# A change to a kernel

A Trainium2 kernel in raw Bass. Each change is traced through the code before it is run; then its result is given, and at the end why.

## The inputs

From the reference program:

~~~python
D_MODEL = 1024
BATCH = 1
SEQ = 128
DEPTH = 2
DEC_BATCH = 1
DEC_SEQ = 1024
PAST_LEN = 128
GRID_W = 64
N_MIXERS = 2
N_MLA = (DEPTH + 1) // 2
N_SSM = DEPTH // 2
N_MOD = 6
EPS = 1e-6
MLA_HEADS = 8
QK_NOPE = 128
QK_ROPE = 64
V_HEAD = 128
Q_LORA = 384
KV_LORA = 256
ROPE_THETA = 10000.0
ROPE_PAIRS_PER_AXIS = QK_ROPE // 4
Q_BLOCK = 128
ATTN_SCALE = (QK_NOPE + QK_ROPE) ** -0.5
D_INNER = 2 * D_MODEL
SSM_HEAD_DIM = 64
SSM_HEADS = D_INNER // SSM_HEAD_DIM
SSM_GROUPS = 4
D_STATE = 128
D_CONV = 3
CHUNK = 128
CONV_DIM = D_INNER + 2 * SSM_GROUPS * D_STATE
IN_PROJ_DIM = D_INNER + CONV_DIM + 2 * SSM_HEADS
N_EXPERTS = 16
D_FF_EXPERT = 1024
CAPACITY_FACTOR = 2
kernel_name = 'hybrid_mla_ssd_ecmoe_diffusion_step'
~~~

The reference program's inputs, by name, type and shape:

~~~text
x_prompt: float32 [1, 128, 1024]
x_sample: float32 [1, 1024, 1024]
cache_ckv: float32 [1, 1, 128, 256]
cache_krope: float32 [1, 1, 128, 64]
state_ssm: float32 [1, 1, 2, 32, 64, 128]
c: float32 [1, 1024]
c_ctx: float32 [1024]
w_mod: float32 [2, 1024, 6144]
b_mod: float32 [2, 6144]
norm1_g: float32 [2, 1024]
norm2_g: float32 [2, 1024]
final_norm_g: float32 [1024]
mla_w_dq: float32 [1, 1024, 384]
mla_q_norm_g: float32 [1, 384]
mla_w_uq: float32 [1, 384, 1536]
mla_w_dkv: float32 [1, 1024, 320]
mla_kv_norm_g: float32 [1, 256]
mla_w_ukv: float32 [1, 256, 2048]
mla_w_o: float32 [1, 1024, 1024]
ssm_w_in: float32 [1, 1024, 5184]
ssm_conv_w: float32 [1, 3072, 3]
ssm_conv_b: float32 [1, 3072]
ssm_dt_bias: float32 [1, 2, 32]
ssm_a_log: float32 [1, 2, 32]
ssm_d_skip: float32 [1, 32]
ssm_norm_g: float32 [1, 2048]
ssm_w_out: float32 [1, 2048, 1024]
moe_w_router: float32 [2, 1024, 16]
moe_w_gate: float32 [2, 16, 1024, 1024]
moe_w_up: float32 [2, 16, 1024, 1024]
moe_w_down: float32 [2, 16, 1024, 1024]
~~~

## The kernel

This version passes the check below. Parts that the changes do not touch are left out, as marked.

~~~python
from contextlib import ExitStack
import numpy as np
import concourse.bass as bass
from concourse import mybir
F32 = mybir.dt.float32
F32R = mybir.dt.float32r
U32 = mybir.dt.uint32
ACT = mybir.ActivationFunctionType
ALU = mybir.AluOpType
X = mybir.AxisListType.X
P = 128
D = 1024
KD = D // P
SEQ, DEC = 128, 1024
T = SEQ + DEC
NB = T // P
TILE = 384
NT = T // TILE
# ... lines 19 to 39 left out
NE = 16
# ... lines 41 to 62 left out
def exact_products(pe, out, left, right, first=True, last=True):
    (lh, ll), (rh, rl) = left, right
    pe.matmul(out, lh, rh, start=first, stop=False)
# ... lines 66 to 90 left out
class Modulation:
    R = 4
    ROWS, COLS = 7, 6
    def __init__(self, st, g, io, l, groups, ring=4, room=None):
        self.g, self.io, self.l, self.groups, self.R = g, io, l, groups, ring
# ... lines 96 to 110 left out
        PS, g = self.g.PS, self.g
# ... lines 112 to 120 left out
    def turn(self, pe, at):
        PS, g = self.g.PS, self.g
# ... lines 123 to 125 left out
        for m in range(4):
            last = pe.transpose(PS[:, self.COLS, P * m:P * m + P], self.row[:, P * m:P * m + P], g.ident[:])
# ... lines 128 to 134 left out
        PS, g, l = self.g.PS, self.g, self.l
# ... lines 136 to 156 left out
def start(nc, g, io, hT, room):
    with Stage(nc, "start") as st:
# ... lines 159 to 167 left out
        turned_s, cols, cond_ok = st.sem("turned_s"), st.sem("cols"), st.sem("cond_ok")
        x_in = [st.sem(f"x_in{i}") for i in range(3)]
        sq, ms, rt, rs, xn_ok = st.sem("sq"), st.sem("ms"), st.sem("rt"), st.sem("rs"), st.sem("xn_ok")
        turned, ev_a, ev_d = st.sem("turned"), st.sem("ev_a"), st.sem("ev_d")
        mod = Modulation(st, g, io, 0, [0, 1], room=room)
        PS = g.PS
        def out_cols(i, u):
            return bass.ds(i * 3 * P + u * P, P)
        with nc.Block(no_gpsimd_drain=True) as block:
# ... lines 177 to 180 left out
            def _(act):
# ... lines 182 to 193 left out
                act.wait_ge(cols, 6)
# ... lines 195 to 206 left out
                with act.Fori(0, 3) as i:
                    for u in range(3):
                        act.wait_ge(turned, 3 * i + u + 1)
# ... lines 210 to 215 left out
            def _(pool):
                pool.memset(g.ident[:], 0.0).then_inc(made, 1)
                pool.memset(g.ones[:], 1.0).then_inc(made, 1)
                pool.wait_ge(made, 2)
                pool.affine_select(out=g.ident[:], in_=g.ident[:], compare_op=ALU.not_equal, fill=1.0, base=0,
# ... lines 221 to 231 left out
            def _(pe):
                pe.wait_ge(small, 16 * 10)
                pe.wait_ge(made, 3)
                pe.transpose(PS[:, 1, 0:V_ALL], rows_b[:], g.ident[0:V_ALL, 0:V_ALL]).then_inc(turned_s, 1)
                pe.transpose(PS[:, 0, 0:96], rows_a[:], g.ident[0:96, 0:96]).then_inc(turned_s, 1)
                for j in range(3):
                    pe.transpose(PS[:, 2 + j, 0:MC], rows_c[:, j:3 * P:3], g.ident[0:MC, 0:MC]).then_inc(turned_s, 1)
                pe.wait_ge(cols, 6)
                pe.wait_ge(cond_ok, 2)
                mod.tensor(pe, 0)
                def turn_block(i, u):
# ... lines 243 to 245 left out
                    for k in range(KD):
                        last = pe.transpose(PS[:, 2 * u + k // 4, P * (k % 4):P * (k % 4) + P], xn[:, u, P * k:P * k + P], g.ident[:])
                    last.then_inc(turned, 1)
# ... lines 249 to 258 left out
            def _(dve):
                dve.memset(g.cond[:], 0.0).then_inc(cols, 1)
                dve.wait_ge(turned_s, 1)
                dve.tensor_copy(g.vcol[:], PS[:, 1, 0:V_ALL]).then_inc(cols, 1)
                dve.wait_ge(turned_s, 5)
                dve.tensor_copy(g.bcol[:], PS[:, 0, 0:96]).then_inc(cols, 1)
                for j in range(3):
                    dve.tensor_copy(g.convw[:, j, :], PS[:, 2 + j, 0:MC]).then_inc(cols, 1)
# ... lines 267 to 271 left out
                def scale_block(i, u):
                    dve.wait_ge(turned, 3 * i)
                    dve.tensor_scalar(xn[:, u], x[:, bass.ds(3 * i + u, 1), :].squeeze(1),
                                      rstd[:, bass.ds(3 * i + u, 1)], None, ALU.mult).then_inc(xn_ok, 1)
                def evacuate(i, u):
                    dve.wait_ge(turned, 3 * i + u + 1)
# ... lines 278 to 294 left out
def norm(nc, g, io, layer, which, hT=None, q=None):
    with Stage(nc, f"norm{layer}{which}") as st:
# ... lines 297 to 308 left out
        turned = st.sem("turned")
        ev_a = st.sem("ev_a")
        ev_d = st.sem("ev_d")
        PS = g.PS
# ... lines 313 to 340 left out
        with nc.Block(no_gpsimd_drain=True) as block:
# ... lines 342 to 360 left out
            def _(act):
# ... lines 362 to 369 left out
                with act.Fori(0, 3) as i:
                    for u in range(3):
                        act.wait_ge(turned, 3 * i + u + 1)
# ... lines 373 to 394 left out
            def _(dve):
# ... lines 396 to 403 left out
                with dve.Fori(0, 3) as i:
                    for u in range(3):
                        dve.wait_ge(turned, 3 * i)
# ... lines 407 to 410 left out
                    for u in range(3):
                        dve.wait_ge(turned, 3 * i + u + 1)
# ... lines 413 to 440 left out
            if split:
                @block.gpsimd
                def _(pool):
                    with pool.Fori(0, 3) as i:
                        for u in range(3):
                            cols = bass.ds(i * 3 * P + u * P, P)
                            pool.wait_ge(hi_ok, 3 * i + u + 1)
                            pool.tensor_tensor(hT[1][:, :, cols], hs[:, u], hT[0][:, :, cols].bitcast(F32),
                                               ALU.subtract).then_inc(lo_ok, 1)
            @block.tensor
            def _(pe):
# ... lines 452 to 455 left out
                with pe.Fori(0, 3) as i:
                    for u in range(3):
# ... lines 458 to 460 left out
                        for k in range(KD):
                            last = pe.transpose(PS[:, 2 * u + k // 4, P * (k % 4):P * (k % 4) + P],
                                                xn[:, u, P * k:P * k + P], g.ident[:])
                        last.then_inc(turned, 1)
# ... lines 465 to 475 left out
                if router:
                    pe.wait_ge(pr_ok, 1)
                    for b in range(1, NB):
                        lane, c = (0, P * (b - 1)) if b < 5 else (32, P * (b - 5))
                        last = pe.matmul(PS[lane:lane + 32, lane // 32, c:c + P], pr[:, b], g.ident[:], start=True, stop=True)
                        if b in (4, 8):
                            last.then_inc(pt, 1)
                    pe.transpose(PS[0:32, 2, 0:P], pr[:, 0], g.ident[:]).then_inc(pt, 1)
def mla_project(nc, g, io, hT, m):
    with Stage(nc, "proj") as st:
        w = st.sb("w", [P, KD, QR + KVR + 2 * ROPE])
        sqr = st.sb("sqr", [P, KQ + KKV, TILE])
        root = st.sb("root", [P, 2, TILE])
        rinv = st.sb("rinv", [P, 2, TILE])
        kc = st.sb("kc", [P, TILE])
        qf = st.sb("qf", [P, KQ, TILE])
# ... lines 492 to 503 left out
        PS = g.PS
        NM = KQ + KKV
        def cols(i):
            return bass.ds(i * TILE, TILE)
        def to_split(i):
# ... lines 509 to 511 left out
            c = cols(i)
# ... lines 513 to 515 left out
        with nc.Block(no_gpsimd_drain=True) as block:
# ... lines 517 to 536 left out
            def _(pe):
                pe.wait_ge(cache_in, 48)
                for r in range(KKV):
                    pe.transpose(PS[:, 0, P * r:P * r + P], cc[:, P * r:P * r + P], g.ident[:])
                pe.transpose(PS[:, 0, P * KKV:P * KKV + P], ckr[:], g.ident[:]).then_inc(tp, 1)
                pe.wait_ge(wq_in, 16)
                pe.wait_ge(cache_ok, 2)
                with pe.Fori(0, NT) as i:
                    def project(n):
                        if n == NM:
                            pe.wait_ge(k2_ok, i)
                        else:
                            pe.wait_ge(lat_ok, NM * i + n + 1)
                        for k in range(KD):
                            last = pe.matmul(PS[:, n, 0:TILE], w[:, k, P * n:P * n + P], hT[:, k, cols(i)],
                                             start=(k == 0), stop=(k == KD - 1))
                        last.then_inc(prod, 1)
                    def sum_up(j, n0, n1):
                        pe.wait_ge(sq, NM * i + n1)
                        for n in range(n0, n1):
                            last = pe.matmul(PS[:, 6 + j, 0:TILE], g.ones[:], sqr[:, n, :], start=(n == n0), stop=(n == n1 - 1))
                        last.then_inc(sums, 1)
                    for n in range(KQ):
                        project(n)
                    pe.wait_ge(w_in, 64)
                    project(KQ)
                    sum_up(0, 0, KQ)
                    for n in range(KQ + 1, NM + 1):
                        project(n)
                    sum_up(1, KQ, NM)
                    pe.wait_ge(kc_ok, i + 1)
                    pe.matmul(PS[:, NM, 0:TILE], g.fold[:], kc[:], start=True, stop=True).then_inc(fold, 1)
                pe.wait_ge(rt, 2 * NT)
                mod.tensor(pe, 0)
                pe.wait_ge(lat_ok, NM * NT + NM)
                pe.wait_ge(k2_ok, NT)
                for r in range(KKV):
                    pe.transpose(PS[:, 0, P * r:P * r + P], m.ckv[:, r, 0:P], g.ident[:])
                pe.transpose(PS[:, 0, P * KKV:P * KKV + ROPE], k2[0:ROPE, 0:P], g.ident[0:ROPE, 0:ROPE]).then_inc(tp, 1)
                mod.turn(pe, 0)
            @block.scalar
            def _(act):
# ... lines 579 to 584 left out
                with act.Fori(0, NT) as i:
                    act.wait_ge(sums, 2 * i)
                    def square(n):
                        act.wait_ge(prod, (NM + 1) * i + n + 1)
                        act.activation(sqr[:, n, :], PS[:, n, 0:TILE], ACT.Square).then_inc(sq, 1)
                    def take_root(j, width):
                        act.wait_ge(sums, 2 * i + j + 1)
                        act.activation(root[:, j, :], PS[:, 6 + j, 0:TILE], ACT.Sqrt, scale=1.0 / width,
# ... lines 593 to 604 left out
            def _(pool):
# ... lines 606 to 610 left out
                with pool.Fori(0, NT) as i:
                    rest(i, 3 * i + 2)
            @block.vector
            def _(dve):
# ... lines 615 to 619 left out
                with dve.Fori(0, NT) as i:
                    def latents(j, n0, n1):
# ... lines 622 to 624 left out
                        for n in range(n0, n1):
                            to = qf[:, n] if j == 0 else m.ckv[:, n - KQ, cols(i)]
                            dve.scalar_tensor_tensor(out=to, in0=PS[:, n, 0:TILE], scalar=g.vcol[:, V_QG + n:V_QG + n + 1],
# ... lines 628 to 632 left out
                    dve.tensor_tensor(kc[:], PS[:, NM, 0:TILE], m.rope[:, cols(i)], ALU.mult).then_inc(kc_ok, 1)
                    dve.wait_ge(fold, i + 1)
                    dve.tensor_copy(k2[:, cols(i)], PS[:, NM, 0:TILE]).then_inc(k2_ok, 1)
# ... lines 636 to 647 left out
def mla_heads(nc, g, io, m, early):
    with Stage(nc, "attn") as st:
# ... lines 650 to 675 left out
        PS = g.PS
# ... lines 677 to 685 left out
        def width_of(j):
            return P if j == 0 else TILE
        def tiles_of(j):
            return 1 if j == 0 else NT
# ... lines 690 to 695 left out
        def tiles(ap):
            return ap.rearrange("p (t n) -> p t n", t=NT)
        def both(pair, *at):
            return pair[0][(slice(None),) + at], pair[1][(slice(None),) + at]
        with nc.Block(no_gpsimd_drain=True) as block:
# ... lines 701 to 709 left out
            def _(pe):
                def query_tile(c0, bank, t, done):
                    for k in range(KQ):
                        last = exact_products(pe, PS[:, bank + t, 0:TILE], both(wq_pair, k, slice(c0, c0 + P)),
                                              both(m.q_pair, k, slice(TILE * t, TILE * t + TILE)), k == 0, k == KQ - 1)
                    if t == NT - 1:
# ... lines 716 to 728 left out
                def transposes(j, n):
                    bank, a0, a1 = groups(j)[n]
                    for a in range(a0, a1):
                        last = pe.transpose(PS[:, bank, P * (a - a0):P * (a - a0) + P], prob[:, j % 2, P * a:P * a + P], g.ident[:])
# ... lines 733 to 744 left out
                def body(h, more):
# ... lines 746 to 759 left out
                    for t in range(NT):
                        last = pe.matmul(PS[:, t, 0:TILE], g.fold[:], q2f[:, TILE * t:TILE * t + TILE], start=True, stop=True)
# ... lines 762 to 802 left out
                for n in range(2):
                    for t in range(NT):
# ... lines 805 to 807 left out
            def _(act):
# ... lines 809 to 827 left out
                def rounded_queries(h):
                    act.wait_ge(q_mm, h + 1)
                    act.copy(tiles(qT[0][:]), PS[:, 3:6, 0:TILE]).then_inc(q_hi, 1)
                rounded_weights(0)
                rounded_queries(0)
                def body(h, more):
# ... lines 834 to 838 left out
                    act.copy(tiles(q2[:]), PS[:, 0:NT, 0:TILE]).then_inc(q2_hi, 1)
# ... lines 840 to 858 left out
            def _(dve):
# ... lines 860 to 882 left out
                def rest_of_queries(h):
                    dve.wait_ge(q_hi, h + 1)
                    dve.tensor_tensor(tiles(qT[1][:]), PS[:, 3:6, 0:TILE], tiles(qT[0][:]).bitcast(F32),
                                      ALU.subtract).then_inc(q_ok, 1)
                def turned_queries(h):
                    dve.wait_ge(q2_mm, h + 1)
                    dve.tensor_tensor(tiles(q2f), PS[:, 0:NT, 0:TILE], tiles(m.rope[:]), ALU.mult).then_inc(q2f_ok, 1)
# ... lines 890 to 892 left out
                def body(h, more):
# ... lines 894 to 901 left out
                    dve.tensor_tensor(tiles(q2[low]), PS[low, 0:NT, 0:TILE], tiles(q2[low]).bitcast(F32),
# ... lines 903 to 948 left out
def project_out(nc, g, io, name, layer, kd, ks, w_dram, take, early):
    with Stage(nc, name) as st:
# ... lines 951 to 970 left out
        PS = g.PS
        with nc.Block(no_gpsimd_drain=True) as block:
# ... lines 973 to 992 left out
            def _(pe):
                pe.sem_inc(mm, 1)
                for j in range(2):
                    pe.wait_ge(gr_in, j + 1)
                    for k in range(KD):
                        last = pe.matmul(PS[:, 2 * j + k // 4, P * (k % 4):P * (k % 4) + P], t[:, j, P * k:P * k + P], g.ident[:],
# ... lines 999 to 1026 left out
            def _(act):
                first = [p for p in late if p in to_split]
                for p in first:
# ... lines 1030 to 1035 left out
                for p in late:
                    if p not in first:
# ... lines 1038 to 1088 left out
def mla_out(nc, g, io, m, early):
    def take(st, mm):
# ... lines 1091 to 1093 left out
        def scalar(act, n, u, b, grp):
            act.wait_ge(mm, n)
            cols = bass.ds(b * P, P) if grp else slice(0, P)
            act.copy(oc[:, u], m.oT[:, :, cols])
            act.copy(oc_hi[:, u], m.oT[:, :, cols]).then_inc(oc_hi_ok, 1)
# ... lines 1099 to 1118 left out
def choose(nc, g, io, layer, mw):
    with Stage(nc, f"topk{layer}") as st:
# ... lines 1121 to 1125 left out
        turned = st.sb("turned", [P, 2, 2, NE])
# ... lines 1127 to 1134 left out
        PS = g.PS
        mod = Modulation(st, g, io, layer + 1, [0, 1]) if layer + 1 < DEPTH else None
        with nc.Block(no_gpsimd_drain=True) as block:
# ... lines 1138 to 1150 left out
            def _(act):
# ... lines 1152 to 1155 left out
                for h in range(2):
                    act.copy(turned[:, h].rearrange("p b e -> p (b e)"), PS[:, 3 * h, 0:2 * NE]).then_inc(t_ok, 1)
            @block.vector
            def _(dve):
                def rounds(values, lanes, first, count, before):
                    steps = Steps(dve, chain, before=before)
                    for i in range(count):
                        best, found = (t[0:lanes, first + 8 * i:first + 8 * i + 8] for t in (vals, at))
# ... lines 1164 to 1201 left out
            def _(pe):
# ... lines 1203 to 1207 left out
                for h in range(2):
                    lanes = slice(32 * h, 32 * h + NE)
                    for j, t in enumerate((rows, vals)):
                        last = pe.transpose(PS[:, 3 * h, NE * j:NE * j + NE], t[lanes, 0:CAP_S], g.ident[lanes, lanes])
# ... lines 1212 to 1214 left out
                for h, order in ((0, g.ident), (1, flip)):
                    last = pe.matmul(PS[:, 1, 2 * NE * h:2 * NE * h + 2 * NE], order[:], turned[:, h].rearrange("p b e -> p (b e)"),
# ... lines 1217 to 1219 left out
                ident = g.ident[0:NE, 0:NE]
                pe.transpose(PS[:, 2, 0:NE], rows_p[:].rearrange("e k c -> e (k c)"), ident)
                pe.transpose(PS[:, 2, NE:2 * NE], vals_p[:].rearrange("e k c -> e (k c)"), ident).then_inc(tp, 1)
def experts(nc, g, io, layer, mw):
    with Stage(nc, f"moe{layer}") as st:
# ... lines 1225 to 1250 left out
        PS = g.PS
# ... lines 1252 to 1260 left out
        with nc.Block(no_gpsimd_drain=True) as block:
# ... lines 1262 to 1319 left out
            def _(pe):
                def tokens(e, up_read):
                    pe.wait_ge(xs_in, 16 * e + 16)
                    for k in range(KD):
                        last = pe.transpose(PS[:, 6 + k // 4, P * (k % 4):P * (k % 4) + P], x_s[:, P * k:P * k + P], g.ident[:])
# ... lines 1325 to 1328 left out
                    pe.transpose(PS[:, 3, 0:P], x_p[:], g.ident[:]).then_inc(x_mm, 1)
                pe.sem_inc(d_mm, 1)
                pe.wait_ge(g2_in, 3)
                for k in range(KD):
                    pe.matmul(PS[:, k // 4, P * (k % 4):P * (k % 4) + P], sg[:, k, 0:P], g.ident[:], start=True, stop=True)
                picks = hid_p[:].rearrange("p k u c -> p (k u c)")
                for i in range(2):
                    last = pe.matmul(PS[:, 2, P * i:P * i + P], picks[:, P * i:P * i + P], g.ident[:], start=True, stop=True)
# ... lines 1337 to 1464 left out
def ssm_gate_and_steps(nc, g, io, hT, q):
    with Stage(nc, "ssmz") as st:
# ... lines 1467 to 1488 left out
        PS = g.PS
# ... lines 1490 to 1500 left out
        with nc.Block(no_gpsimd_drain=True) as block:
# ... lines 1502 to 1524 left out
            def _(pe):
                pe.wait_ge(dt_lo, 1)
                for t in range(NT):
                    c = slice(TILE * t, TILE * t + TILE)
                    for k in range(KD):
                        both = wdt_both[:, k].rearrange("p a n -> p (a n)")
                        pe.matmul(PS[:, t, 0:TILE], both, h_hi[:, k, c], start=(k == 0), stop=False)
                        last = pe.matmul(PS[:, t, 0:TILE], both, h_lo[:, k, c], start=False, stop=(k == KD - 1))
# ... lines 1533 to 1561 left out
            def _(act):
# ... lines 1563 to 1571 left out
                for t in range(NT):
                    act.wait_ge(dtT_mm, t + 1)
                    act.copy(dtT[:, TILE * t:TILE * t + TILE], PS[:, t, 0:TILE]).then_inc(dtT_ok, 1)
# ... lines 1575 to 1597 left out
                    dve.tensor_tensor(w_lo[:, slot], w[:, slot], w_hi[:, slot].bitcast(F32), ALU.subtract).then_inc(lo_ok, 1)
                dve.wait_ge(dt_hi, 1)
                dve.tensor_tensor(wdt_lo, wdt, wdt_hi.bitcast(F32), ALU.subtract).then_inc(dt_lo, 1)
                rest(0, 0)
                dve.wait_ge(small, 48)
                dve.wait_ge(dt_mm, 1)
                vv = v[:].rearrange("p (d b h) -> p d b h", d=2, b=NB)
                for d in range(2):
                    for b0, b1, bank in ((0, 8, 4), (8, 9, 5)):
                        dve.tensor_tensor(vv[:, d, b0:b1],
                                          PS[:, bank, 0:64 * (b1 - b0)].rearrange("p (b d h) -> p b d h", d=2, h=SH)[:, :, d],
                                          bias[:, SH * d:SH * d + SH].unsqueeze(1).to_broadcast([P, b1 - b0, SH]),
                                          ALU.add).then_inc(v_ok, 1)
                steps, powers = Steps(dve, chain), Steps(dve, power)
                dve.wait_ge(e_ok, 2)
                steps.alone(dve.tensor_scalar(s2[:], e[:], 2.0, None, ALU.add))
                steps.alone(dve.reciprocal(s2[:], s2[:]))
                steps.alone(dve.tensor_tensor(s2[:], s2[:], e[:], ALU.mult))
                steps.alone(dve.tensor_tensor(q2[:], s2[:], s2[:], ALU.mult))
                steps.alone(dve.tensor_scalar(pw[:], q2[:], 1.0 / 15, 1.0 / 13, ALU.mult, ALU.add))
                for c in (11, 9, 7, 5, 3):
                    powers.alone(dve.tensor_tensor(pw[:], pw[:], q2[:], ALU.mult))
                    powers.alone(dve.tensor_scalar(pw[:], pw[:], 1.0 / c, None, ALU.add))
                steps.alone(dve.tensor_tensor(pw[:], pw[:], q2[:], ALU.mult))
                steps.alone(dve.scalar_tensor_tensor(out=pw[:], in0=pw[:], scalar=1.0, in1=s2[:], op0=ALU.add, op1=ALU.mult))
                steps.alone(dve.tensor_scalar(v[:], v[:], 0.0, None, ALU.max))
                dt = q.dt[:].rearrange("p d b h -> p (d b h)")
                steps.alone(dve.scalar_tensor_tensor(out=dt, in0=pw[:], scalar=2.0, in1=v[:], op0=ALU.mult, op1=ALU.add))
                dve.wait_ge(a_ok, 1)
                steps.alone(dve.tensor_scalar(a[:], a[:], -1.0, None, ALU.mult))
                for d in range(2):
                    steps.did(dve.tensor_tensor(q.da[:, d], q.dt[:, d],
                                                a[:, SH * d:SH * d + SH].unsqueeze(1).to_broadcast([P, NB, SH]), ALU.mult))
                steps.settle()
                assert steps.n == 12
                with dve.Fori(0, NC_ // 2 - 1) as i:
                    rest(2 * i + 1, 1)
                    rest(2 * i + 2, 0)
                rest(NC_ - 1, 1)
                for d in range(2):
                    dve.wait_ge(exps, 2 * d + 2)
                    dd = diff[:, d].rearrange("p b h -> p (b h)")
                    powers.alone(dve.tensor_copy(dd, PS[:, 7, 0:NB * SH]))
                    steps.alone(dve.tensor_tensor(dd, dd, PS[:, 6, 0:NB * SH], ALU.subtract))
                dve.wait_ge(exps, 5)
                dve.tensor_tensor(q.toend[:], diff[:], q.dt[:], ALU.mult).then_inc(a_ok, 1)
def load_states(sp, io, q):
    for d in range(2):
        sp.dma_start(q.raw[:, d], io["state_ssm"][0, 0, d].rearrange("h p n -> (h p) n").rearrange(
            "(m q) n -> q m n", q=P)).then_inc(q.raw_in, 16)
def load_block(sp, g, x, b_, sem, rows):
    sp.dma_start(x, g.xs[rows, :]).then_inc(sem, 16)
    sp.dma_start(b_, g.btok[rows, :]).then_inc(sem, 16)
def ssm_conv(nc, g, io, hT, q):
    with Stage(nc, "conv") as st:
        q.conv_ahead.end_in(st)
        w1 = st.sb("w1", [P, KD, P])
        w = [q.conv_w0, w1[:]]
        w_hi = st.sb("w_hi", [P, 2, KD, P], F32R)
        w_lo = st.sb("w_lo", [P, 2, KD, P], F32R)
        W = T + 4
        at_p, at_s = 1, SEQ + 3
        pre = st.sb("pre", [P, 2, W])
        acc = st.sb("acc", [P, 2, W])
        acc2 = st.sb("acc2", [P, W])
        act_ = st.sb("act", [P, 2, W])
        tok = st.sb("tok", [P, 2, NB, P])
        w_in = [q.conv_w0_in, st.sem("w_in1")]
        hi_ok, lo_ok = st.sem("hi_ok"), st.sem("lo_ok")
        zero, mm, pre_ok, chain = st.sem("zero"), st.sem("mm"), st.sem("pre_ok"), st.sem("chain")
        acc_ok, silu_ok, tp, ta_ok, td_ok = st.sem("acc_ok"), st.sem("silu_ok"), st.sem("tp"), st.sem("ta_ok"), st.sem("td_ok")
        saved_t = [st.sem("saved_t0"), st.sem("saved_t1")]
        saved_c = [st.sem("saved_c0"), st.sem("saved_c1")]
        PS = g.PS
        w_dram = io["ssm_w_in"][0].rearrange("(k p) n -> p k n", p=P)
        h_hi, h_lo = hT
        def turns(eng, body):
            with eng.Fori(0, DI // 512) as i:
                body(4 * i, "x", i)
            body(DI // P, "b", DI // 512)
# ... lines 1678 to 1683 stand in the diff
                def load(m, s):
                    sp.dma_start(w[s], w_dram[:, :, bass.ds(m * P + DI, P)]).then_inc(w_in[s], 16)
                load(1, 1)
                load_states(sp, io, q)
                with sp.Fori(1, MC // 2) as i:
                    for s in range(2):
                        sp.wait_ge(lo_ok, 2 * i + s - 1)
                        load(2 * i + s, s)
                for s in saved_t:
                    sp.wait_ge(s, 16 * 10)
                for d, b in ((0, 1), (1, DEC // P)):
                    load_block(sp, g, q.st_x0[:, d], q.st_b0[:, d], q.st_in0[d], slice(P * b, P * b + P))
            @block.gpsimd
            def _(pool):
                for s in range(2):
                    pool.memset(pre[:, s], 0.0).then_inc(zero, 1)
                def body(m0, kind, i):
                    for v in range(4):
                        if kind != "c":
                            pool.wait_ge(ta_ok, 4 * i + v + 1)
                            pool.wait_ge(td_ok, 8 * i + 2 * v + 2)
                            out = g.xs if kind == "x" else g.btok
                            c = bass.ds(m0 * P + P * v, P) if kind == "x" else slice(P * v, P * v + P)
                            pool.dma_start(out.rearrange("(b p) c -> p b c", p=P)[:, :, c], tok[:, v % 2]
                                           ).then_inc(saved_t[v % 2], 16)
                        if kind != "x":
                            pool.wait_ge(silu_ok, 4 * i + v + 1)
                            out = g.bT if kind == "b" else g.cT
                            s = saved_c[v % 2]
                            pool.dma_start(out[P * v:P * v + P, 0:SEQ], act_[:, v % 2, at_p:at_p + SEQ]).then_inc(s, 16)
                            pool.dma_start(out[P * v:P * v + P, SEQ:T], act_[:, v % 2, at_s:at_s + DEC]).then_inc(s, 16)
                turns(pool, body)
                for s in saved_t:
                    pool.wait_ge(s, 16 * 10)
                for s in saved_c:
# ... lines 1719 to 1729 stand in the diff
                                                  (h_hi[:, k, c], h_lo[:, k, c]), k == 0, k == KD - 1)
                    last.then_inc(mm, 1)
                def turn(i, v):
                    pe.wait_ge(silu_ok, 4 * i + v + 1)
# ... lines 1734 to 1747 stand in the diff
                        project(i + 1, 0)
                        turn(i, 3)
                project(0, 0, first=True)
                turns(pe, body)
            @block.scalar
            def _(act):
                def rounded(i, v, first=False):
                    act.wait_ge(w_in[v % 2], 32 * i + 16 * (v // 2) + 16)
                    if not first:
                        act.wait_ge(mm, 4 * i + v - 1)
                    act.copy(w_hi[:, v % 2], w[v % 2]).then_inc(hi_ok, 1)
                def take(i, v, first=False):
                    act.wait_ge(mm, 4 * i + v + 1)
                    if not first:
                        act.wait_ge(acc_ok, 4 * i + v - 1)
                    s, b0 = v % 2, 3 * (v % 2)
                    act.copy(pre[:, s, at_p:at_p + SEQ], PS[:, b0, 0:SEQ])
                    act.copy(pre[:, s, at_s:at_s + TILE - SEQ], PS[:, b0, SEQ:TILE])
                    act.copy(pre[:, s, at_s + TILE - SEQ:at_s + DEC].rearrange("p (t n) -> p t n", t=2),
                             PS[:, b0 + 1:b0 + 3, 0:TILE]).then_inc(pre_ok, 1)
                def silu(i, v, kind, first=False):
                    act.wait_ge(acc_ok, 4 * i + v + 1)
                    if kind != "c" and not first:
                        act.wait_ge(tp, 12 * i + 3 * (v - 1))
                    if kind == "b" and v >= 2:
                        act.wait_ge(saved_c[v % 2], 32)
                    if kind == "c":
                        act.wait_ge(saved_c[v % 2], 64 + 32 * (v // 2))
                    act.activation(act_[:, v % 2, 1:W - 1], acc[:, v % 2, 1:W - 1], ACT.Silu).then_inc(silu_ok, 1)
                def turned(i, v):
                    act.wait_ge(tp, 12 * i + 3 * v + 2)
                    act.wait_ge(saved_t[v % 2], 32 * i + 16 * (v // 2))
                    act.copy(tok[:, v % 2, 4:8], PS[:, 7, :].rearrange("p (b c) -> p b c", c=P)).then_inc(ta_ok, 1)
                def body(m0, kind, i):
                    for v in range(1, 4):
                        if kind != "c" or v < 3:
                            rounded(i + (v + 1) // 4, (v + 1) % 4)
                        take(i, v)
                        if kind != "c":
                            turned(i, v - 1)
                        silu(i, v, kind)
                    if kind != "c":
                        rounded(i + 1, 1)
                        take(i + 1, 0)
                        turned(i, 3)
                        silu(i + 1, 0, "c" if kind == "b" else "x")
                rounded(0, 0, first=True)
                rounded(0, 1, first=True)
                act.wait_ge(zero, 2)
                take(0, 0, first=True)
                silu(0, 0, "x", first=True)
                turns(act, body)
            @block.vector
            def _(dve):
                def rest(i, v):
                    dve.wait_ge(hi_ok, 4 * i + v + 1)
                    dve.tensor_tensor(w_lo[:, v % 2], w[v % 2], w_hi[:, v % 2].bitcast(F32), ALU.subtract).then_inc(lo_ok, 1)
                def convolve(m0, i, v, first=False):
                    s = v % 2
                    m = m0 + v
                    n = slice(1, W - 1)
                    wj = [g.convw[:, j, bass.ds(m, 1)] for j in range(3)]
                    steps = Steps(dve, chain, i, 8, 2 * v)
                    dve.wait_ge(pre_ok, 4 * i + v + 1)
                    if not first:
                        dve.wait_ge(silu_ok, 4 * i + v - 1)
                    steps.alone(dve.tensor_scalar(acc[:, s, n], pre[:, s, n], wj[1], g.vcol[:, bass.ds(m + V_CB, 1)],
                                                  ALU.mult, ALU.add))
                    steps.alone(dve.scalar_tensor_tensor(out=acc2[:, n], in0=pre[:, s, 0:W - 2], scalar=wj[0],
                                                         in1=acc[:, s, n], op0=ALU.mult, op1=ALU.add))
                    dve.scalar_tensor_tensor(out=acc[:, s, n], in0=pre[:, s, 2:W], scalar=wj[2],
                                             in1=acc2[:, n], op0=ALU.mult, op1=ALU.add).then_inc(acc_ok, 1)
                def turned(i, v):
                    dve.wait_ge(tp, 12 * i + 3 * v + 1)
# ... lines 1822 to 1828 stand in the diff
                            rest(i + (v + 1) // 4, (v + 1) % 4)
                        if kind != "c":
                            turned(i, v - 1)
                        convolve(m0, i, v)
                    if kind != "c":
                        rest(i + 1, 1)
                        turned(i, 3)
                        convolve(m0 + 4, i + 1, 0)
                rest(0, 0)
                rest(0, 1)
                convolve(0, 0, 0, first=True)
                turns(dve, body)
def load_products(sp, g, q, rows, u):
    sp.dma_start(q.ssd_bT[:, u], g.bT.rearrange("(k p) t -> p k t", p=P)[:, :, rows]).then_inc(q.ld_c[u], 16)
    sp.dma_start(q.ssd_cT[:, u], g.cT.rearrange("(k p) t -> p k t", p=P)[:, :, rows]).then_inc(q.ld_c[u], 16)
def load_x(sp, g, q, rows, u):
    sp.dma_start(q.ssd_x[:, u], g.xs[rows, :]).then_inc(q.ld_x[u], 16)
def ssm_states(nc, g, io, q):
    NQ = DEC // P
    with Stage(nc, "states") as st:
        q.st_ahead.end_in(st)
        raw = q.raw
        x1, b1 = st.sb("x1", [P, 2, DI]), st.sb("b1", [P, 2, GN])
        x, b_ = [q.st_x0, x1], [q.st_b0, b1]
        xw = st.sb("xw", [P, 2, DI])
        h = st.sb("h", [P, 2, 2, DI])
        fin = q.ssd_hin[:, 1].rearrange("p d (m n) -> p d m n", n=NS)
        x_in = [[q.st_in0[d], st.sem(f"x_in{d}1")] for d in range(2)]
        raw_in, fin_out = q.raw_in, q.fin_out
        init_mm, init_ok = st.sem("init_mm"), st.sem("init_ok")
        xw_ok = [st.sem("xw_ok0"), st.sem("xw_ok1")]
        s_mm = [st.sem("s_mm0"), st.sem("s_mm1")]
        h_ok = [st.sem("h_ok0"), st.sem("h_ok1")]
        dec_ok = [st.sem("dec_ok0"), st.sem("dec_ok1")]
        h_out = [[st.sem(f"h_out{d}{u}") for u in range(2)] for d in range(2)]
        fin_mm, fin_ok, zero = st.sem("fin_mm"), st.sem("fin_ok"), st.sem("zero")
        PS = g.PS
        NBK = DI // P
        def loop(eng, body):
            with eng.Fori(0, NQ // 2) as i:
                for u in range(2):
                    body(2 * i + u, u, (2 * i + u + 1, i * -2 + NQ - u))
            body(NQ, 0, (0, 0))
        def rows(b, n):
            return bass.ds(b * P, P) if n is not NQ else slice(0, P)
        with nc.Block(no_gpsimd_drain=True) as block:
            @block.sync
            def _(sp):
                def body(n, u, bs):
                    for d in range(2):
                        sp.wait_ge(s_mm[d], n)
                        load_block(sp, g, x[u][:, d], b_[u][:, d], x_in[d][u], rows(bs[d], n))
                for d, b in ((0, 2), (1, DEC // P - 1)):
                    load_block(sp, g, x1[:, d], b1[:, d], x_in[d][1], slice(P * b, P * b + P))
                with sp.Fori(1, NQ // 2) as i:
                    for u in range(2):
                        body(2 * i + u, u, (2 * i + u + 1, i * -2 + NQ - u))
                body(NQ, 0, (0, 0))
                load_products(sp, g, q, slice(0, P), 0)
                load_x(sp, g, q, slice(0, P), 0)
            @block.gpsimd
            def _(pool):
                def body(n, u, bs):
                    for d in range(2):
                        pool.wait_ge(x_in[d][u], 16 * n + 32 - 16 * u)
                        pool.wait_ge(s_mm[d], n + 1)
                        te = q.toend[:, d, bass.ds(bs[d], 1)] if n is not NQ else q.toend[:, d, 0:1]
                        pool.tensor_tensor(xw[:, d].rearrange("p (h c) -> p h c", c=HD),
                                           x[u][:, d].rearrange("p (h c) -> p h c", c=HD),
                                           te.squeeze(1).unsqueeze(2).to_broadcast([P, SH, HD]), ALU.mult).then_inc(xw_ok[d], 1)
                loop(pool, body)
            @block.tensor
            def _(pe):
                pe.wait_ge(raw_in, 32)
                for d in range(2):
                    pe.sem_inc(s_mm[d], 1)
                for d in range(2):
                    for m in range(NBK):
                        last = pe.transpose(PS[:, 4 * d + m // 4, P * (m % 4):P * (m % 4) + P], raw[:, d, m], g.ident[:])
                    last.then_inc(init_mm, 1)
# ... lines 1909 to 1917 left out
                for d in range(2):
                    pe.wait_ge(h_ok[d], NQ + 3)
                    for m in range(NBK):
                        last = pe.transpose(PS[:, 4 * d + m // 4, P * (m % 4):P * (m % 4) + P], h[:, d, 1, P * m:P * m + P], g.ident[:])
# ... lines 1922 to 1972 left out
def ssm_outputs(nc, g, io, q, early):
    with Stage(nc, "ssd") as st:
# ... lines 1975 to 1997 left out
        PS = g.PS
# ... lines 1999 to 2009 left out
        with nc.Block(no_gpsimd_drain=True) as block:
# ... lines 2011 to 2033 left out
            def _(pe):
# ... lines 2035 to 2039 left out
                def segments(n, k, first=False):
                    if not first:
# ... lines 2042 to 2051 left out
                segments(0, 0, first=True)
# ... lines 2053 to 2078 left out
            def _(pool):
# ... lines 2080 to 2086 left out
                def build(n, u, k, first=False, dirs=(0, 1)):
                    pool.wait_ge(step_ok, 2 * n + 2)
                    for d in dirs:
                        c = 8 * n + 2 * k + d
                        if not first:
# ... lines 2092 to 2108 left out
                build(0, 0, 0, first=True)
                build(0, 0, 1, first=True)
# ... lines 2111 to 2156 left out
            def _(dve):
# ... lines 2158 to 2168 left out
                def own_steps(n):
                    dve.wait_ge(cb_mm, n + 1)
                    dve.tensor_tensor(own[:], PS[:, 5, :].rearrange("p (k i) -> p k i", k=SG),
                                      g.ident[:].unsqueeze(1).to_broadcast([P, SG, P]), ALU.mult).then_inc(own_ok, 1)
# ... lines 2173 to 2211 left out
def ssm_out(nc, g, io, q, early):
    KI, KS = DI // P, 4
    def take(st, mm):
# ... lines 2215 to 2227 left out
        PS = g.PS
# ... lines 2229 to 2265 left out
        def tensor(pe, n, u):
# ... lines 2267 to 2270 left out
            for k in range(KI):
                last = pe.transpose(PS[:, 4 + k // 4, P * (k % 4):P * (k % 4) + P], y[:, u, P * k:P * k + P], g.ident[:])
# ... lines 2273 to 2345 left out
def build(nc, io):
    g = Shared()
    ctx = ExitStack()
    with ctx:
        def sb(name, shape, dt=F32):
            return ctx.enter_context(nc.sbuf_tensor(name, shape, dt))
        g.PS = ctx.enter_context(nc.psum_tensor("banks", [P, 8, 512], F32))
        g.ident = sb("ident", [P, P])
# ... lines 2354 to 2368 left out
        g.res = nc.dram_tensor("res", [T, D], F32, kind="Internal").ap()
        g.normed = nc.dram_tensor("normed", [T, D], F32, kind="Internal").ap()
        g.z, g.xs, g.y, g.btok, g.bT, g.cT, g.hin = (
            nc.dram_tensor("d_" + name, shape, F32, kind="Internal").ap()
# ... lines 2373 to 2455 left out
def kernel(**inputs):
# ... lines 2457 to 2461 left out
    for name in _INS:
        a = _np.ascontiguousarray(inputs[name])
        arrays["in_" + name] = a
        drams[name] = nc.dram_tensor("in_" + name, a.shape, F32, kind="ExternalInput").ap()
    tab = rope_table()
    arrays["in_rope"] = tab
    drams["rope"] = nc.dram_tensor("in_rope", tab.shape, F32, kind="ExternalInput").ap()
    for name, shape in _OUTS:
        drams[name] = nc.dram_tensor("out_" + name, shape, F32, kind="ExternalOutput").ap()
# ... lines 2471 to 2473 left out
~~~

## The check

Each version is built for the chip and then run in the instruction-level simulator with its race detector on. The run must end, and the outputs must be finite and agree with the reference within bounds. A version can fail by a data race, a semaphore race, a deadlock, NaN or inf, wrong values, a read of memory that it has not written, or a refusal by the build. The simulator fills memory that was never written with NaN and refuses most reads of bytes that still belong to an earlier tile.

## Change 1, to the kernel above

~~~diff
--- before.py
+++ after.py
@@ -1678,6 +1678,8 @@
             body(DI // P + 4, "c", DI // 512 + 1)
         def cols(b):
             return slice(at_p, at_p + P) if b == 0 else slice(at_s + P * (b - 1), at_s + P * b)
+        def last_block(v):
+            return PS[:, 3 * (v % 2) + 2, TILE:TILE + P]
         with nc.Block(no_gpsimd_drain=True) as block:
             @block.sync
             def _(sp):
@@ -1719,11 +1721,13 @@
                     pool.wait_ge(s, 16 * 8)
             @block.tensor
             def _(pe):
-                def project(i, v, first=False):
+                def project(i, v, first=False, turned=True):
                     pe.wait_ge(lo_ok, 4 * i + v + 1)
                     if not first:
                         pe.wait_ge(pre_ok, 4 * i + v - 1)
                     for t in range(NT):
+                        if t == NT - 1 and not first and turned:
+                            pe.wait_ge(td_ok, 8 * i + 2 * v - 2)
                         c = slice(TILE * t, TILE * t + TILE)
                         for k in range(KD):
                             last = exact_products(pe, PS[:, 3 * (v % 2) + t, 0:TILE], (w_hi[:, v % 2, k], w_lo[:, v % 2, k]),
@@ -1734,14 +1738,13 @@
                     pe.wait_ge(td_ok, 8 * i + 2 * v)
                     pe.wait_ge(ta_ok, 4 * i + v)
                     for b in range(NB):
-                        if b == 8:
-                            pe.wait_ge(td_ok, 8 * i + 2 * v + 1)
-                        last = pe.transpose(PS[:, 6 + b // 4 % 2, P * (b % 4):P * (b % 4) + P], act_[:, v % 2, cols(b)], g.ident[:])
+                        out = PS[:, 6 + b // 4, P * (b % 4):P * (b % 4) + P] if b < 8 else last_block(v)
+                        last = pe.transpose(out, act_[:, v % 2, cols(b)], g.ident[:])
                         if b in (3, 7, 8):
                             last.then_inc(tp, 1)
                 def body(m0, kind, i):
                     for v in range(1, 4):
-                        project(i, v)
+                        project(i, v, turned=kind != "c" or v == 1)
                         if kind != "c":
                             turn(i, v - 1)
                     if kind != "c":
@@ -1822,7 +1825,7 @@
                     dve.wait_ge(saved_t[v % 2], 32 * i + 16 * (v // 2))
                     dve.tensor_copy(tok[:, v % 2, 0:4], PS[:, 6, :].rearrange("p (b c) -> p b c", c=P)).then_inc(td_ok, 1)
                     dve.wait_ge(tp, 12 * i + 3 * v + 3)
-                    dve.tensor_copy(tok[:, v % 2, 8], PS[:, 6, 0:P]).then_inc(td_ok, 1)
+                    dve.tensor_copy(tok[:, v % 2, 8], last_block(v)).then_inc(td_ok, 1)
                 def body(m0, kind, i):
                     for v in range(1, 4):
                         if kind != "c" or v < 3:
~~~

### Trace

1. The diff, hunk by hunk.
- Hunk 1 adds `last_block(v)`: PSUM bank 3*(v%2)+2 (bank 2 or 5), columns 384 to 512.
- Hunk 2 adds a `turned` argument to `project`, and before the third tile a wait `td_ok >= 8 * i + 2 * v - 2`.
- Hunk 3 sends transposed block 8 to `last_block(v)` instead of bank 6 columns 0:128, drops the wait `td_ok >= 8 * i + 2 * v + 1`, and passes `turned=kind != "c" or v == 1`.
- Hunk 4 makes the vector copy of block 8 read `last_block(v)`.

2. Shapes and bounds. TILE + P = 384 + 128 = 512, and `banks` is `[P, 8, 512]` in F32, so the block ends exactly at the bank end. The transpose output is [128, 128] in one bank, and `tok[:, v % 2, 8]` is [128, 128]. Blocks b = 0..7 go to bank 6 + b//4, that is 6 for 0..3 and 7 for 4..7, as before. TensorE writes PSUM, VectorE reads it into SBUF: legal. The names `out`, `last_block` and `PS` are bound before use; the argument `turned` is local to `project` and hides nothing needed there.

3. What does the dropped wait leave open? It kept block 8 from overwriting bank 6 while the vector engine copied blocks 0..3. Nothing now writes bank 6 a second time in one turn. The next turn's first write is behind `pe.wait_ge(td_ok, 8 * i + 2 * v)`, both copies of turn v-1, and `ta_ok` for bank 7. Counts: each turn still gives 3 to `tp` and 2 to `td_ok`.

4. Can the transpose into bank 2 or 5 break an open accumulation? The Trainium skill's PSUM page says a `first_mm` write clears the written bits of the whole bank in the touched quadrants, so another open group there would be spoiled. PE order in the body is project(1), turn(0), project(2), turn(1), project(3), turn(2), project(i+1,0), turn(3). turn(0) writes bank 2 after project(0) closed its group with k == KD - 1 and before project(2) opens bank 2. turn(3) writes bank 5 after project(i+1,0), which uses banks 0..2. Project and turn do not interleave, so no group is open in the bank written. project(2) starts bank 2 with k == 0, `start=first` in `exact_products`. The last lines of that helper are left out, but the change does not alter the calls.

5. Does PE write the bank while the scalar engine still reads it? `take(i, v)` reads banks b0..b0+2, columns 0:384, and its last copy, the one reading bank b0+2, signals `pre_ok`. turn(i, v) waits `silu_ok >= 4i+v+1`. Behind it stands `silu` waiting `acc_ok >= 4i+v+1`, and `convolve` waiting `pre_ok >= 4i+v+1`. The chain take, convolve, silu, turn runs through completion semaphores, so the bank 2 read is over before the transpose. The next scalar reader of bank 2 is take(v+2), behind `mm` of project(v+2).

6. Does project(v+2) overwrite or collide with the bank while the vector engine reads block 8? Columns differ, but the PSUM page makes any two engines on one bank and quadrant a collision. project(i, v) touches bank 3*(v%2)+2 only for t = 2, after `td_ok >= 8i+2v-2`. Turn v-2 has finished both copies at 8i+2(v-2)+2 = 8i+2v-2: exact.
- i=0, v=1: value 0, bank 5 unused by a turn so far. i=0, v=2: 2, turned(0,0) done. v=3: 4, turned(0,1) done.
- project(1,0): 8-2 = 6, turned(0,2) done, bank 2.
- i=1, v=1: 8, turned(0,3) done, bank 5. i=2, v=2: 18 = 16+2, turned(2,0) done.
- project(0,0) is `first` and has no earlier turn.
Tiles t = 0, 1 use banks 0, 1 or 3, 4, which no turn reads.

7. The tail. DI // 512 = 4, so x runs i = 0..3, b is i = 4, c is i = 5. In b, project(5,0) has the default and waits 38, which is turned(4,2). In c, v=1 waits 40, which turned(4,3) brings: 5 turns of 4 with 2 each is 40 in all. v=2 and v=3 have `turned` false; otherwise they would wait 42 and 44, never reached. Is their bank free? Bank 2 was last turned by (4,2), covered by the wait of project(5,0); bank 5 by (4,3), covered by project(5,1). No gap.

8. Does the new wait make a cycle? Take project(0,2) waiting for `td_ok` 2. The vector queue in body v=1 is rest(0,2), turned(0,0), convolve(1). rest(2) needs `hi_ok` 3, from rounded(0,2), which waits `mm >= 1`: project(0) is done. turned(0,0) needs `tp` 1 and 3 from turn(0,0), issued by PE before project(2), and `saved_t` 0. It does not need project(2).
For a middle trip, project(i+1,0) waits for turned(i,2). On the vector queue before it stand rest(i+1,0), whose weight rounding waits `mm >= 4i+3` (project(i,2)), then turned(i,2). That needs turn(i,2), ahead of project(i+1,0) on PE, and `saved_t[0] >= 32i+16`, the DMA of v=0, which the pool queue issues from `ta_ok` and `td_ok` of v=0. In b the pool also waits `silu_ok` of an equal or earlier v, already met. project(i+1,1) needs turned(i,3), likewise preceded by turn(i,3); the rest(i+1,1) ahead of it needs rounded(i+1,1), which waits `mm >= 4i+4`, project(i,3). No edge points back at the waiting projection.

9. The vector read of `last_block(v)`: who writes it first? turn(i,v) block 8 carries the third `tp` increment, and the copy waits `tp >= 12 * i + 3 * v + 3`. The same full 128 columns and partitions are written. A possible slip would be the parity: `last_block(v)` in both places takes the turned v, from `turn(i, v - 1)` and `turned(i, v - 1)`, or 3 and 3, so writer and reader agree. While that read runs, PE may be in turn v+1 or project of the other parity, or tiles 0 and 1: no shared bank. turn v+1 waits for `td_ok` 8i+2v+2 in any case.

10. Other uses of the moved signals. Reuse of `act_` by silu waits `tp >= 12 * i + 3 * (v - 1)`, which is the third increment of turn v-2, still after block 8 was read. The pool's DMA waits `td_ok >= 8 * i + 2 * v + 2`, still after both tok copies. `td_ok` is raised by one engine in order, so no wait can be met by a foreign increment; values stay non-negative at every trip.

11. Weighing. No fault was met. The riskiest new access is block 8 sharing bank 2 or 5 with the projection tile; toward the next projection it is closed by `pe.wait_ge(td_ok, 8 * i + 2 * v - 2)`, toward the scalar reader by `pe.wait_ge(silu_ok, 4 * i + v + 1)`. The tail exception matches the last turns exactly. The forecast is a pass; what remains open is only unseen code.

Verdict before the run: it passes the check (chance of passing: 95 in 100).

### Result

The version passed the check. It also gave the right result on a Trainium2 chip.

## Why change 1 passed

A near version failed with a data race:

~~~text
PsumBankConflict: PSUM bank conflict (core 0): DVE READ(banks) and the earlier PE WRITE(banks) both use PSUM bank 0, partitions 0-31, and nothing orders them: the earlier instruction is PE instruction #9817 and engine DVE is only synchronized with PE instructions through #9798.
Prior Instruction I-7335 :  PE Matmult out=[dt.float32@banks_set:[[4096, 128], [1, 384]]] in=[dt.float32r@h_hi_set+6912:[[9216, 128], [1, 384]], dt.float32r@conv_w_hi_set+768:[[2048, 128], [1, 128]]] start_tensor_calc=False stop_tensor_calc=False tile_size=(128, 128) tile_position=(0, 0) 
[cut]
~~~

From that version to this one:

~~~diff
--- before.py
+++ after.py
@@ -1680,5 +1680,5 @@
             return slice(at_p, at_p + P) if b == 0 else slice(at_s + P * (b - 1), at_s + P * b)
         def last_block(v):
-            return PS[:, 3 * (v % 2), TILE:TILE + P]
+            return PS[:, 3 * (v % 2) + 2, TILE:TILE + P]
         with nc.Block(no_gpsimd_drain=True) as block:
             @block.sync
@@ -1722,9 +1722,11 @@
             @block.tensor
             def _(pe):
-                def project(i, v, first=False):
+                def project(i, v, first=False, turned=True):
                     pe.wait_ge(lo_ok, 4 * i + v + 1)
                     if not first:
                         pe.wait_ge(pre_ok, 4 * i + v - 1)
                     for t in range(NT):
+                        if t == NT - 1 and not first and turned:
+                            pe.wait_ge(td_ok, 8 * i + 2 * v - 2)
                         c = slice(TILE * t, TILE * t + TILE)
                         for k in range(KD):
@@ -1743,5 +1745,5 @@
                 def body(m0, kind, i):
                     for v in range(1, 4):
-                        project(i, v)
+                        project(i, v, turned=kind != "c" or v == 1)
                         if kind != "c":
                             turn(i, v - 1)
~~~

The weak spot is block 8, which now lies in a bank that a later projection writes. TensorE's next work after `turn(i, v)` is the projection of the same parity, v+2, while VectorE may still be copying `last_block(v)`. The columns differ (384:512 against 0:384), but the Trainium skill's PSUM page makes any two engines on one bank and quadrant a collision, and the message applies the same rule.

Two lines keep it right together. `last_block` takes `3 * (v % 2) + 2`, the bank of the projection's third tile only, and `pe.wait_ge(td_ok, 8 * i + 2 * v - 2)` stands before that tile, so the block 8 copy two turns back has finished. Tiles 0 and 1 may run meanwhile in other banks.

The near version put block 8 in `3 * (v % 2)`, the first tile's bank, without the wait. Its message shows a VectorE read of bank 0 unordered with a matmul into bank 0, columns 0:384. The operand offsets 6912 and 768 give k = 6 of tile 0 with weight slot 0. VectorE knew TensorE only through #9798, likely block 8's transpose; #9817 is 19 later, which fits three products for each of k = 0..5 and then the first of k = 6. In the starting kernel block 8 used bank 6, which no projection writes.

The trace in hindsight. The forecast was right. Step 6 decided it: 8i+2v-2 is exactly the count after both copies of turn v-2, and only tile 2 touches that bank. Recounted: 0, 2, 4, 6, 8 and 18 hold.

Step 9 is false in "PE may be in turn v+1 or project of the other parity": after `turn(i, v)` TensorE issues the projection v+2, of the same parity, and stops before tile 2 until `td_ok` arrives.

Step 7's 38 and 40, and the never-reached 42 and 44, are correct. Step 4 rested partly on the left-out lines of `exact_products`; the pass settles for this run that no sum was spoiled. The run also bears out step 8's answer that the new wait makes no cycle.

Step 10 is incomplete where it says that reuse of `act_` waits on `tp`: for kind "c" `silu` skips that wait. There the last turns have read `act_` because `take` first waits for `mm` of a projection that TensorE issues after them.

To carry over. When a PSUM scratch block moves into the unused columns of a matmul's bank, find the next TensorE write to that bank, not to those columns, and check that it waits for the copy; then check that the wait's value is reached in the last trips.
